# A change to a kernel

A Trainium2 kernel in raw Bass for eight cores. Each change is traced through the code before it is run; then its result is given, and at the end why.

## The inputs

From the reference program:

~~~python
D_MODEL = 1024
BATCH = 8
SEQ = 2048
DEPTH = 1
DEC_BATCH = 128
DEC_SEQ = 1
PAST_LEN = 16384
PAGE_SIZE = 128
D_A = D_MODEL
G_A = 8
D_B = D_MODEL
G_B = 8
DG_B = D_B // G_B
CHUNK = 128
CONV_W = 3
D_FF = 2816
P_DIM = 256
N_IN = 3 * D_A + 2 * D_B + 2 * D_MODEL
EPS = 1e-6
kernel_name = "hybrid_shortconv_gmlp_convffn_step"
def setup_inputs(seed: int = 0) -> dict:
    key = jax.random.key(seed)
    ks = jax.random.split(key, 24)
    f32 = jnp.float32
    def nrm(k, shape, scale):
        return jax.random.normal(k, shape, f32) * scale
    def gain(k, shape):
        return 1.0 + 0.05 * jax.random.normal(k, shape, f32)
    return {
        "x_prompt": nrm(ks[0], (BATCH, SEQ, D_MODEL), 1.0),
        "x_sample": nrm(ks[1], (DEC_BATCH, DEC_SEQ, D_MODEL), 1.0),
        "p_prompt": nrm(ks[2], (DEPTH, BATCH, SEQ, P_DIM), 1.0),
        "p_sample": nrm(ks[3], (DEPTH, DEC_BATCH, DEC_SEQ, P_DIM), 1.0),
        "state_conv_a": nrm(ks[4], (DEPTH, DEC_BATCH, CONV_W - 1, D_A), 1.0),
        "state_conv_ffn": nrm(ks[5], (DEPTH, DEC_BATCH, CONV_W - 1, 2 * D_FF), 1.0),
        "g_mix": gain(ks[6], (DEPTH, D_MODEL)),
        "w_in": nrm(ks[7], (DEPTH, D_MODEL, N_IN), D_MODEL ** -0.5),
        "w_conv_a": nrm(ks[8], (DEPTH, CONV_W, D_A), CONV_W ** -0.5),
        "w_out_a": nrm(ks[9], (DEPTH, D_A, D_MODEL), D_A ** -0.5),
        "g_v": gain(ks[10], (DEPTH, D_B)),
        "w_spatial": nrm(ks[11], (DEPTH, G_B, CHUNK, CHUNK), CHUNK ** -0.5),
        "b_spatial": 1.0 + 0.05 * jax.random.normal(ks[12], (DEPTH, G_B, CHUNK), f32),
        "w_out_b": nrm(ks[13], (DEPTH, D_B, D_MODEL), D_B ** -0.5),
        "w_o": nrm(ks[14], (DEPTH, D_MODEL, D_MODEL), 0.5 * D_MODEL ** -0.5),
        "g_ffn": gain(ks[15], (DEPTH, D_MODEL)),
        "w_up": nrm(ks[16], (DEPTH, D_MODEL, 2 * D_FF), D_MODEL ** -0.5),
        "w_conv_ffn": nrm(ks[17], (DEPTH, CONV_W, 2 * D_FF), CONV_W ** -0.5),
        "w_down": nrm(ks[18], (DEPTH, D_FF, D_MODEL), 0.5 * D_FF ** -0.5),
        "g_ple": gain(ks[19], (DEPTH, D_MODEL)),
        "w_ple_gate": nrm(ks[20], (DEPTH, D_MODEL, D_MODEL), D_MODEL ** -0.5),
        "w_ple": nrm(ks[21], (DEPTH, P_DIM, D_MODEL), P_DIM ** -0.5),
        "g_final": gain(ks[22], (D_MODEL,)),
    }
~~~

## The kernel

This version passes the check below. Parts that the changes do not touch are left out, as marked.

~~~python
import contextlib
import itertools
import numpy as np
import concourse.bass as bass
import concourse.mybir as mybir
from concourse.bass_utils import run_bass_kernel_spmd
F32 = mybir.dt.float32
BF16 = mybir.dt.bfloat16
AF = mybir.ActivationFunctionType
ALU = mybir.AluOpType
D = 1024
SEQ = 2048
NS = 16
DFF = 2816
NIN = 7168
PD = 256
EPS = 1e-6
NCORES = 8
TT = 1040
WB = 1044
NCST = 128 + 56 + 132 + 8
def slab_items():
# ... lines 23 to 44 left out
ITEMS = slab_items()
ITEM_W = {"w256": 256, "w512": 512, "ple": 1024}
ITEM_OFF = list(itertools.accumulate([128 * nk * ITEM_W[kind] for kind, _, _, nk, _ in ITEMS], initial=0))
NWPK = ITEM_OFF[-1]
class Prog:
    ENGS = ("pe", "act", "dve", "pool", "sp")
    def __init__(self):
        self.ops = {e: [] for e in self.ENGS}
        self.ticket = {e: 0 for e in self.ENGS}
        self.pending = {e: False for e in self.ENGS}
        self.last_write = {}
        self.readers = {}
        self.known = {e: {} for e in self.ENGS}
        self.dma_count = {}
# ... lines 59 to 73 left out
        waits = []
# ... lines 75 to 83 left out
    def _register(self, tok, reads, writes):
        for r in reads:
            d = self.readers.setdefault(r, {})
            if d.get(tok[0], 0) < tok[1]:
                d[tok[0]] = tok[1]
        for w in writes:
            self.last_write[w] = tok
            self.readers[w] = {}
    @staticmethod
    def _flat(seq):
        out = []
        for x in seq:
            if isinstance(x, list):
                out.extend(x)
            else:
                out.append(x)
        return out
    def op(self, eng, fn, reads=(), writes=(), signal=True):
        reads = self._flat(reads); writes = self._flat(writes)
        waits = self._deps(eng, reads, writes)
        if signal:
            self.ticket[eng] += 1
            tok = (eng, self.ticket[eng])
            self.pending[eng] = False
        else:
            tok = (eng, self.ticket[eng] + 1)
            self.pending[eng] = True
        self.ops[eng].append((fn, waits, ("eng", eng) if signal else None))
        self._register(tok, reads, writes)
        return tok
    def dma(self, eng, fn, sem, reads=(), writes=(), tok_override=None):
        reads = self._flat(reads); writes = self._flat(writes)
        waits = self._deps(eng, reads, writes)
        self.dma_count[sem] = self.dma_count.get(sem, 0) + 1
        tok = tok_override or (sem, 16 * self.dma_count[sem])
        self.ops[eng].append((fn, waits, ("dma", sem)))
        self._register(tok, reads, writes)
        return tok
    def final_wait(self, eng, toks):
        deps = {}
        for k, v in toks:
            deps[k] = max(deps.get(k, 0), v)
        self.ops[eng].append((None, list(deps.items()), None))
    def sem_names(self):
        names = set(self.ENGS)
        names.update(self.dma_count.keys())
        return sorted(names)
    def emit(self, block, sems):
        engmap = {"pe": block.tensor, "act": block.scalar, "dve": block.vector,
                  "pool": block.gpsimd, "sp": block.sync}
        for e in self.ENGS:
            ops = self.ops[e]
# ... lines 136 to 138 left out
            def body(engine, ops=ops):
                for fn, waits, sig in ops:
                    for k, v in waits:
                        engine.wait_ge(sems[k], v)
                    if fn is None:
                        continue
                    ins = fn(engine)
                    if sig is not None:
                        if sig[0] == "eng":
                            ins.then_inc(sems[sig[1]], 1)
                        else:
                            ins.then_inc(sems[sig[1]], 16)
            engmap[e](body)
class Rot:
    def __init__(self, items):
        self.items = items
        self.i = 0
        self.held = set()
    def get(self, hold=False):
        while True:
            q = self.i % len(self.items)
            self.i += 1
            if q not in self.held:
                break
        if hold:
            self.held.add(q)
        return self.items[q]
    def free(self, res):
        self.held = {q for q in self.held if self.items[q][1] != res}
def bc_mid(ap, reps):
    p = [list(x) for x in ap.ap]
    return bass.AP(ap.tensor, ap.offset, [p[0], [0, reps], p[1]])
def bc_last(ap, reps):
    p = [list(x) for x in ap.ap]
    return bass.AP(ap.tensor, ap.offset, [p[0], p[1], [0, reps]])
def build_program():
    nc = bass.Bass("TRN2", target_bir_lowering=False)
    P = Prog()
    def din(name, shape):
        return nc.dram_tensor(name, list(shape), F32, kind="ExternalInput").ap()
    def dout(name, shape):
        return nc.dram_tensor(name, list(shape), F32, kind="ExternalOutput").ap()
# ... lines 181 to 192 left out
    with es:
        def sb(name, shape, dt):
            return es.enter_context(nc.sbuf_tensor("s_" + name, list(shape), dt))
# ... lines 196 to 209 left out
        cst = sb("cst", [128, NCST], F32)
        idf = cst[:, 0:128]; cols1 = cst[:, 128:184]; wcfT = cst[:, 184:316]; w00 = cst[:, 316:324]
        idb = sb("idb", [128, 128], BF16)
        ones = sb("ones", [128, 128], BF16)
        WsT = sb("WsT", [128, 8, 128], BF16)
        Ds = sb("Ds", [16, 8, 16], BF16)
        bbcw = sb("bbcw", [128, 1024], F32)
        bbc = bbcw[:, :].rearrange("p (j t) -> p j t", j=8)
# ... lines 218 to 233 left out
        PS = es.enter_context(nc.psum_tensor("pq", [128, 4096], F32))
        wideR = Rot([(wides[i], [("wd", i, 0), ("wd", i, 1)]) for i in range(8)])
        xnbR = Rot([(xnbs[i], ("xnb", i)) for i in range(6)])
        class PsRot:
            def __init__(self):
                self.i = 0
                self.held = set()
            def get(self, n=1, hold=False):
                for d in range(16):
                    s = (self.i + d) % 8
                    if s + n <= 8 and not any(b in self.held for b in range(s, s + n)):
                        break
                else:
                    raise RuntimeError("no psum banks")
                self.i = (s + n) % 8
                if hold:
                    self.held.update(range(s, s + n))
                return PS[:, s * 512:(s + n) * 512], [("ps", b) for b in range(s, s + n)]
            def free(self, res):
                for r in res:
                    self.held.discard(r[1])
            def at(self, s, n=1):
                return PS[:, s * 512:(s + n) * 512], [("ps", b) for b in range(s, s + n)]
        psR = PsRot()
        tp_ctr = [0]
        def tp_bank():
            tp_ctr[0] += 1
            return psR.at(6 + tp_ctr[0] % 2)
        stat_ctr = [0]
        def stat():
            i = stat_ctr[0]
            stat_ctr[0] += 1
            assert i < 96
            return i
        def gcols(gi):
            return cols1[:, gi * 8:gi * 8 + 8]
        def wca(tap, j):
            return cols1[:, 32 + tap * 8 + j: 32 + tap * 8 + j + 1]
        def wcf(tap, c):
            return wcfT[:, tap * 44 + c: tap * 44 + c + 1]
        def MM(out, lhsT, rhs, start, stop, reads, writes, signal):
            P.op("pe", lambda e: e.matmul(out, lhsT=lhsT, rhs=rhs, start=start, stop=stop),
                 reads=reads, writes=writes, signal=signal)
        def TP(out, in_, ident, reads, writes, signal):
            P.op("pe", lambda e: e.transpose(out=out, in_=in_, identity=ident), reads=reads, writes=writes, signal=signal)
        def ACTV(out, in_, func, reads, writes, **kw):
            P.op("act", lambda e: e.activation(out=out, in_=in_, func=func, **kw), reads=reads, writes=writes)
        def ACP(out, in_, reads, writes):
            P.op("act", lambda e: e.copy(out=out, in_=in_), reads=reads, writes=writes)
        def TTT(eng, out, in0, in1, op, reads, writes):
            P.op(eng, lambda e: e.tensor_tensor(out=out, in0=in0, in1=in1, op=op), reads=reads, writes=writes)
        def STT(out, in0, scalar, in1, op0, op1, reads, writes):
            P.op("dve", lambda e: e.scalar_tensor_tensor(out=out, in0=in0, scalar=scalar, in1=in1, op0=op0, op1=op1),
                 reads=reads, writes=writes)
        def CPY(eng, out, in_, reads, writes):
            P.op(eng, lambda e: e.tensor_copy(out=out, in_=in_), reads=reads, writes=writes)
        outs_tok = []
        def store(dst, src, sem, src_res):
            outs_tok.append(P.dma("sp", (lambda e: e.dma_start(out=dst, in_=src)), sem, reads=[src_res]))
        def sem_of(res):
            return "st%d" % res[0][1]
        all_items = ITEMS + ITEMS
        NIT = len(all_items)
        class Ring:
            def __init__(self):
                self.next_load = 0
                self.limit = 1
                self.slot_ptr = 0
                self.occupant = [None] * 8
                self.released = set()
                self.item_slot = {}
            def _try_load(self):
                i = self.next_load
                if i >= NIT or i >= self.limit:
                    return False
                kind, w, k0, nk, c0 = all_items[i]
                ns = 2 if kind == "w512" else 1
                s = self.slot_ptr
                if ns == 2 and s % 2 == 1:
                    s = (s + 1) % 8
                for q in range(ns):
                    occ = self.occupant[(s + q) % 8]
                    if occ is not None and occ not in self.released:
                        return False
                width = ITEM_W[kind]
                flat = ring[:, s:s + ns, :].rearrange("p a b -> p (a b)")
                land = flat[:, 0:nk * width]
                dst = land.rearrange("p (k n) -> p k n", k=nk)
                o = ITEM_OFF[i % len(ITEMS)]
                wsrc = wpk_d[o:o + 128 * nk * width].rearrange("(p l) -> p l", p=128)
                res = [("ring", (s + q) % 8) for q in range(ns)]
                P.dma("pool", (lambda e: e.dma_start(out=land, in_=wsrc)), f"wr{s}", writes=res)
                for q in range(ns):
                    self.occupant[(s + q) % 8] = i
                self.item_slot[i] = (dst, res)
                self.slot_ptr = (s + ns) % 8
                self.next_load += 1
                return True
            def prefetch(self):
                while self._try_load():
                    pass
            def release(self, i):
                self.released.add(i)
                self.prefetch()
        R = Ring()
        item_ctr = [0]
        def next_item():
            i = item_ctr[0]
            item_ctr[0] += 1
            R.prefetch()
            assert i in R.item_slot, (i, R.next_load)
            dst, res = R.item_slot[i]
            return i, dst, res
        def load(dst, src, sem, writes, eng="sp", reads=()):
            P.dma(eng, (lambda e: e.dma_start(out=dst, in_=src)), sem, reads=reads, writes=writes)
        def load_h(pss, t, after=()):
            r0 = pss * 1024 + t * 128
            P.dma("sp", (lambda e: e.dma_start(out=h[:, t, :], in_=x_d[r0:r0 + 128, :])), f"xh{t}", reads=after, writes=[("h", t)])
        def load_xst(t):
            r0 = 1024 + t * 128
            P.dma("sp", (lambda e: e.dma_start(out=xst[t], in_=x_d[r0:r0 + 128, :])), f"xq{t}",
                  reads=["R1busy"], writes=[("xst", t)])
        load(cst[:, :], cst_d[:, :], "ldcst", ["cst"], eng="act")
        load_h(0, 0)
        load_h(0, 1)
        P.op("pool", lambda e: e.memset(mhalf[:], -0.5), writes=["mhalf"])
        P.op("pool", lambda e: e.memset(epsc[:, 0:1], EPS), writes=["epsc"])
        P.op("pool", lambda e: e.memset(epsc[:, 1:2], 4.0 * EPS), writes=["epsc"])
        R.prefetch()
        v0r = R.item_slot[0][1]
        for t, after in ((2, [("h", 0)]), (3, v0r), (4, [("h", 1)] + v0r), (5, [("h", 2)]), (6, [("h", 3)]), (7, [("h", 4)])):
            load_h(0, t, after)
        P.op("pool", lambda e: e.memset(ones[:], 1.0 / 1024.0), writes=["ones"])
        P.op("pool", lambda e: e.memset(carry_a[:], 0.0), writes=[("carry_a", j) for j in range(8)])
        ACTV(st_r[:, 95:96], mhalf[:, 0:1], AF.Gelu_apprx_tanh, ["mhalf"], [("rr", 95)])
        CPY("dve", idb[:], idf, ["cst"], ["idb"])
        def load_gain(g):
            load(gbc[:], g.partition_broadcast(128), "ldg", ["gbc"])
        def setup_loads():
            rd = [("vn", 7)]
            load(gbc[:], g_v.partition_broadcast(128), "ldg", ["gbc"], reads=rd)
            stg = [wideR.get(hold=True) for _ in range(2)]
            load(stg[0][0][:, 0:1024], w_spatial[:, :], "ldws", [stg[0][1]])
            load(stg[1][0][:, 0:128], tri_d[:, :], "ldtri", [stg[1][1]])
            load(bbcw[:, :], b_spatial.rearrange("j t -> (j t)").partition_broadcast(128), "ldbb", ["bbc"])
            load(saT[:].rearrange("p s r j -> p (s r j)"), sa_d[:, :], "ldsa", ["saT"])
            load(sfT[:].rearrange("p s r c -> p (s r c)"), sf_d[:, :], "ldsf", ["sfT"])
            load(hs[:].rearrange("p k s -> p (k s)"), xs_d[:, :], "ldxs", ["hs"])
            load(gfbc[:], g_final.partition_broadcast(128), "ldgf", ["gfbc"])
            return stg
        def setup_spatial(stg):
            (ws, wsr), (tr, trr) = stg
            TTT("dve", WsT[:], ws[:, 0:1024].rearrange("p (j t) -> p j t", j=8), bc_mid(tr[:, 0:128], 8), ALU.mult, [wsr, trr], ["WsT"])
            for j in range(8):
                P.op("dve", lambda e, j=j: e.tensor_scalar_mul(out=Ds[:, j, :], in0=idf[0:16, 0:16], scalar1=w00[0:16, j:j + 1]),
                     reads=["cst"], writes=["Ds"])
            wideR.free(wsr)
            wideR.free(trr)
        def sumsq(src, reads, junk, junk_res, rows, scale=1.0 / 32.0):
            si = stat()
            ACTV(junk, src, AF.Square, reads, [junk_res, ("ss", si)], scale=scale, accum_out=st_ss[0:rows, si:si + 1])
            return si
        def rstd_col(si, rows, e4=0):
            ss = st_ss[0:rows, si:si + 1]
            TTT("pool", ss, ss, epsc[0:rows, e4:e4 + 1], ALU.add, [("ss", si), "epsc"], [("ss", si)])
            TTT("pool", st_r[0:rows, si:si + 1], ss, mhalf[0:rows, 0:1], ALU.pow, [("ss", si), "mhalf"], [("rr", si)])
        class TileNorm:
            def __init__(self, src, src_res, rows, col0, tile, gi, dma=True, junk=None, eng="dve"):
                self.src, self.src_res, self.rows, self.col0, self.tile, self.gi = src, src_res, rows, col0, tile, gi
                self.dma, self.junk, self.eng = dma, junk, eng
                self.xb = None
            def take(self):
                if self.xb is None:
                    self.xb, self.xbr = xnbR.get(hold=True)
            def sq(self):
                if self.junk is None:
                    self.take()
                    junk, jres = self.xb, self.xbr
                else:
                    junk, jres = self.junk
                self.si = sumsq(self.src, [self.src_res], junk[0:self.rows, 0:D], jres, self.rows)
                rstd_col(self.si, self.rows, 1 if self.gi else 0)
            def scale(self):
                self.take()
                out, r = self.xb[0:self.rows, :], st_r[0:self.rows, self.si:self.si + 1]
                rd = [self.src_res, ("rr", self.si)]
                if self.dma:
                    STT(out, self.src, r, gbc[0:self.rows, :], ALU.mult, ALU.mult, rd + ["gbc"], [self.xbr])
                    dst = xn[:, :, self.col0:self.col0 + self.rows]
                    P.dma("sp", lambda e: e.dma_start_transpose(out=dst, in_=out), f"tr{self.tile}", reads=[self.xbr], writes=[("xn", self.tile)])
                    xnbR.free(self.xbr)
                elif self.eng == "act":
                    ACTV(out, self.src, AF.Identity, rd, [self.xbr], scale=r)
                else:
                    P.op("dve", lambda e: e.tensor_scalar_mul(out=out, in0=self.src, scalar1=r), reads=rd, writes=[self.xbr])
            def tp(self, bank=None):
                pz, pzr = bank if bank is not None else tp_bank()
                pzb = pz.bitcast(BF16)
                r = self.rows
                for k in range(8):
                    TP(pzb[:, k * r:(k + 1) * r], self.xb[0:r, k * 128:(k + 1) * 128], idb[0:r, 0:r], [self.xbr, "idb"], pzr, k == 7)
                TTT("dve", xn[:, :, self.col0:self.col0 + r], pzb[:, 0:8 * r].rearrange("p (k t) -> p k t", k=8),
                    bc_last(gcols(self.gi), r), ALU.mult, pzr + ["cst"], [("xn", self.tile)])
                xnbR.free(self.xbr)
        class Pipe:
            def __init__(self):
                self.q = []
                self.unscaled = []
            def push(self, tn):
                tn.sq()
                self.scale()
                self.unscaled.append(tn)
                if not tn.dma:
                    self.q.append(tn)
            def scale(self):
                while self.unscaled:
                    self.unscaled.pop(0).scale()
            def pop_tp(self, bank=None):
                self.q.pop(0).tp(bank)
        def xtiles(c0, n):
            return [("xn", t) for t in range(c0 // 128, (c0 + n - 1) // 128 + 1)]
        def proj(pt, ptr, wv, wres, u, src, src_res, c0, n):
            for k in range(8):
                MM(pt[:, 0:n], wv[:, k, u * 128:(u + 1) * 128], src[:, k, c0:c0 + n], k == 0, k == 7, wres + src_res, ptr, k == 7)
        def sample_sq():
            sq, sqr = xnbR.get()
            sq3 = sq[:, 0:8 * NS].rearrange("p (k s) -> p k s", k=8)
            ACTV(sq3, hs[:, :, :], AF.Square, ["hs"], [sqr])
            return sq3, sqr
        def sample_norm(gi, out, sqp, bank):
            sq3, sqr = sqp
            pz, pzr = bank
            for k in range(8):
                MM(pz[:, 0:NS], ones[:], sq3[:, k, :], k == 0, k == 7, [sqr, "ones"], pzr, k == 7)
            P.op("dve", lambda e: e.tensor_scalar_add(out=rsS[:, 0, :], in0=pz[:, 0:NS], scalar1=4.0 * EPS if gi else EPS), reads=pzr, writes=["rsS0"])
            TTT("pool", rsS[:, 1, :], rsS[:, 0, :], mhalf[:, :], ALU.pow, ["rsS0", "mhalf"], ["rsS1"])
            wd, wdr = wideR.get(hold=True)
            t3 = wd[:, 0:8 * NS].rearrange("p (k s) -> p k s", k=8)
            def finish():
                TTT("dve", t3, hs[:, :, :], bc_mid(rsS[:, 1, :], 8), ALU.mult, ["hs", "rsS1"], [wdr])
                dst, dst_res = (t3, [wdr]) if out is None else out
                TTT("dve", dst, t3, bc_last(gcols(gi), NS), ALU.mult, [wdr, "cst"], dst_res)
                wideR.free(wdr)
                return wd, wdr
            return finish
        pipeA = Pipe()
        def A_push(pss, t):
            if pss == 0:
                pipeA.push(TileNorm(h[:, t, :], ("h", t), 128, t * 128, t, 0, dma=False))
            else:
                pipeA.push(TileNorm(xst[t], ("xst", t), 128, t * 128, t, 0, dma=False, eng="act"))
        vit = {}
        v_si = {}
        b_ctr = [0]
        def B_mm(pss, half, t):
            if half not in vit:
                vit[half] = next_item()
            _, wv, wres = vit[half]
            rows = NS if t == 8 else 128
            pz, pzr = psR.at(b_ctr[0] % 6)
            b_ctr[0] += 1
            for k in range(8):
                MM(pz[0:rows, :], xn[:, k, t * 128:t * 128 + rows], wv[:, k, :], k == 0, k == 7, wres + [("xn", t)], pzr, k == 7)
            ACTV(vn3[0:rows, t, half * 512:(half + 1) * 512], pz[0:rows, :], AF.Gelu_apprx_tanh, pzr, [("vn", t)])
            if half == 1:
                jk, jkr = xnbR.get()
                v_si[t] = sumsq(vn3[0:rows, t, :], [("vn", t)], jk[0:rows, :], jkr, rows)
                rstd_col(v_si[t], rows)
        def V_norm(pss, t):
            rows = NS if t == 8 else 128
            si = v_si[t]
            if pss == 1 and t >= 7:
                ob, obr = wideR.get()
                STT(ob[0:rows, 0:D], vn3[0:rows, t, :], st_r[0:rows, si:si + 1], gbc[0:rows, :], ALU.mult, ALU.mult,
                    [("vn", t), ("rr", si), "gbc"], [obr])
                store(cv_d[:, :] if t == 7 else cvs_d[:, :], ob[0:rows, 0:D], sem_of(obr), obr)
            STT(vn3[0:rows, t, :], vn3[0:rows, t, :], st_r[0:rows, si:si + 1], gbc[0:rows, :], ALU.mult, ALU.mult,
                [("vn", t), ("rr", si), "gbc"], [("vn", t)])
        heads = []
        for t in range(8):
            jk, jkr = wideR.get()
            heads.append(TileNorm(h[:, t, :], ("h", t), 128, t * 128, t, 0, dma=False, junk=(jk[:, 0:512].bitcast(BF16), jkr)))
            heads[t].sq()
            if t == 5:
                R.limit = 2
                R.prefetch()
        R.limit = NIT
        R.prefetch()
        heads[0].scale()
        heads[1].scale()
        heads[0].tp()
        heads[1].tp()
        heads[2].scale()
        for t in range(8):
            B_mm(0, 0, t)
            if t + 3 < 8:
                heads[t + 3].scale()
            if t + 2 < 8:
                heads[t + 2].tp()
        stg = setup_loads()
        for t in range(8):
            B_mm(0, 1, t)
        for half in range(2):
            R.release(vit.pop(half)[0])
        for pss in range(2):
            samp = pss == 1
            if samp:
                blocks = [(0, 347), (347, 347), (694, 346)]
            else:
                blocks = [(0, 512), (512, 512)]
            NB = len(blocks)
            ntile = 9 if samp else 8
            vjobs = [8] * (ntile - 8) + list(range(8))
            for jp in range(4):
                ix, wx, wxr = next_item()
                ic, wc, wcr = next_item()
                ib, wb, wbr = next_item()
                for u in range(2):
                    j = jp * 2 + u
                    tx, txr = wideR.get(); cx, cxr = wideR.get()
                    if pss == 0:
                        P.op("pool", lambda e, cx=cx: e.memset(cx[:, 0:2], 0.0), writes=[cxr])
                    else:
                        CPY("pool", cx[:, 0:2], carry_a[:, :, j], [("carry_a", j)], [cxr])
                    for bi, (c0, n) in enumerate(blocks):
                        pX, pXr = psR.get()
                        proj(pX, pXr, wx, wxr, u, xn, xtiles(c0, n), c0, n)
                        ACP(tx[:, c0:c0 + n], pX[:, 0:n], pXr, [txr])
                    for bi, (c0, n) in enumerate(blocks):
                        pC, pCr = psR.get()
                        proj(pC, pCr, wc, wcr, u, xn, xtiles(c0, n), c0, n)
                        TTT("dve", cx[:, 2 + c0:2 + c0 + n], pC[:, 0:n], tx[:, c0:c0 + n], ALU.mult, pCr + [txr], [cxr])
                    CPY("pool", carry_a[:, :, j], cx[:, 1024:1026], [cxr], [("carry_a", j)])
                    ACTV(tx[:, 0:1024], cx[:, 0:1024], AF.Identity, [cxr, "cst"], [txr], scale=wca(0, j))
                    STT(tx[:, 0:1024], cx[:, 1:1025], wca(1, j), tx[:, 0:1024], ALU.mult, ALU.add, [cxr, txr, "cst"], [txr])
                    STT(tx[:, 0:1024], cx[:, 2:1026], wca(2, j), tx[:, 0:1024], ALU.mult, ALU.add, [cxr, txr, "cst"], [txr])
                    if samp:
                        STT(tx[:, 1024:1040], cx[:, 1026:1042], wca(2, j), sacca[:, j, :], ALU.mult, ALU.add,
                            [cxr, "sacca", "cst"], [txr])
                        CPY("pool", saT[:, :, 1, j], cx[:, 1026:1042], [cxr, "saT"], [("saTo", j)])
                    for bi, (c0, n) in enumerate(blocks):
                        pB, pBr = psR.get()
                        proj(pB, pBr, wb, wbr, u, xn, xtiles(c0, n), c0, n)
                        TTT("dve", ab[:, j, c0:c0 + n], pB[:, 0:n], tx[:, c0:c0 + n], ALU.mult, pBr + [txr], [("ab", j, bi)])
                    for _ in range(2 if j >= 1 else 0):
                        if vjobs:
                            V_norm(pss, vjobs.pop(0))
                            if not vjobs:
                                load_gain(g_ffn)
                    if pss == 0 and j == 4:
                        setup_spatial(stg)
                R.release(ix); R.release(ic); R.release(ib)
            for jp in range(4):
                iu, wu, wur = next_item()
                for u in range(2):
                    j = jp * 2 + u
                    tu, tur = wideR.get(); ts_, tsr = wideR.get()
                    for bi, (c0, n) in enumerate(blocks):
                        pU, pUr = psR.get()
                        proj(pU, pUr, wu, wur, u, xn, xtiles(c0, n), c0, n)
                        ACTV(tu[:, c0:c0 + n], pU[:, 0:n], AF.Gelu_apprx_tanh, pUr, [tur])
                    pS, pSr = psR.get(2)
                    for t in range(8):
                        MM(pS[:, t * 128:(t + 1) * 128], vn3[:, t, j * 128:(j + 1) * 128], WsT[:, j, :], True, True,
                           [("vn", t), "WsT"], [pSr[t // 4]], t % 4 == 3)
                    TTT("dve", ts_[:, 0:1024].rearrange("p (a t) -> p a t", a=8), pS.rearrange("p (a t) -> p a t", a=8),
                        bc_mid(bbc[:, j, :], 8), ALU.add, pSr + ["bbc"], [tsr])
                    TTT("dve", us[:, j, 0:1024], ts_[:, 0:1024], tu[:, 0:1024], ALU.mult, [tsr, tur], [("us", j)])
                    if samp:
                        pq, pqr = psR.get()
                        MM(pq[:, 0:NS], vn3[0:NS, 8, j * 128:(j + 1) * 128], Ds[:, j, :], True, True, [("vn", 8), "Ds"], pqr, True)
                        STT(us[:, j, 1024:1040], pq[:, 0:NS], bbc[:, j, 0:1], tu[:, 1024:1040], ALU.add, ALU.mult,
                            pqr + [tur, "bbc"], [("us", j)])
                R.release(iu)
            if pss == 0:
                def wv(o, n):
                    return bc_last(o, n)
                sv = [saT[:, :, r, :].rearrange("p s j -> p j s") for r in range(2)]
# ... lines 612 to 621 left out
                TTT("dve", saccf[:], saccf[:], t23, ALU.add, ["saccf", t2r], ["saccf"])
                CPY("pool", saT[:, :, 0, :], saT[:, :, 1, :], ["saT", "sacca"], ["saT"])
                CPY("pool", sfT[:, :, 0, :], sfT[:, :, 1, :], ["sfT", "saccf"], ["sfT"])
            else:
                store(ca_d[:, :], carry_a[:].rearrange("p r j -> p (r j)"), "stca", [("carry_a", j) for j in range(8)])
                store(cas_d[:, :], saT[:].rearrange("p s r j -> p (s r j)"), "stcas", ["saT"] + [("saTo", j) for j in range(8)])
            P.dma("pool", (lambda e, pss=pss: e.dma_start(out=pT[:, :, 0:1024], in_=p_d[:, :, pss * 1024:(pss + 1) * 1024])),
                  "pl", writes=[("pT", 0)])
            if samp:
                P.dma("pool", (lambda e: e.dma_start(out=pT[:, :, 1024:1040], in_=ps_d[:, :, :])), "pls", writes=[("pT", 2)])
            for ip in range(4):
                iga, wga, wgar = next_item()
# ... lines 634 to 636 left out
                for u in range(2):
                    i = ip * 2 + u
                    for bi, (c0, n) in enumerate(blocks):
                        pGA, pGAr = psR.get(); pGB, pGBr = psR.get(); pYA, pYAr = psR.get(); pYB, pYBr = psR.get()
                        proj(pGA, pGAr, wga, wgar, u, xn, xtiles(c0, n), c0, n)
                        proj(pGB, pGBr, wgb, wgbr, u, xn, xtiles(c0, n), c0, n)
# ... lines 643 to 650 left out
                        STT(tB[:, 0:n], tB[:, 0:n], 1.0, pYB[:, 0:n], ALU.add, ALU.mult, [rb] + pYBr, [rb])
                        TTT("pool", m3[:, i, c0:c0 + n], tA[:, 0:n], tB[:, 0:n], ALU.add, [ra, rb], [("m", i, bi)])
                for it in (iga, igb, ioa, iob):
                    R.release(it)
# ... lines 655 to 658 left out
            for t in range(8):
                mres = [("m", k, bi) for bi, (c0, n) in enumerate(blocks) if c0 < (t + 1) * 128 and c0 + n > t * 128 for k in range(8)]
                pO, pOr = psR.at(2 * (t % 3), 2)
                for half in range(2):
                    _, wv_, wvr = wo[half]
                    for k in range(8):
                        MM(pO[:, half * 512:(half + 1) * 512], m3[:, k, t * 128:(t + 1) * 128], wv_[:, k, :], k == 0, k == 7,
                           wvr + mres, [pOr[half]], k == 7)
                if samp and t == 1:
                    pOs, pOsr = psR.at(7)
                    for i in range(8):
                        _, wv_, wvr = wo[i // 4]
                        for k in range(8):
                            MM(pOs[:, i * NS:(i + 1) * NS], wv_[:, k, (i % 4) * 128:(i % 4 + 1) * 128], m3[:, k, 1024:1040], k == 0, k == 7,
                               wvr + [("m", k2, NB - 1) for k2 in range(8)], pOsr, k == 7)
                STT(h[:, t, :], h[:, t, :], 2.0, pO, ALU.mult, ALU.add, pOr + [("h", t)], [("h", t)])
                pipe.push(TileNorm(h[:, t, :], ("h", t), 128, t * 128, t, 1, dma=t < 6))
                if t == 6:
                    load_gain(g_ple)
# ... lines 678 to 680 left out
                if samp and t == 3:
                    s_fin = sample_norm(1, (xn[:, :, 1024:1040], [("xn", 8)]), sqp, psR.at(7))
                if samp and t == 4:
                    s_fin()
# ... lines 685 to 696 left out
            def up_mm(pp, ppr, wv_, wvr, u, q):
                proj(pp[:, q * 512:(q + 1) * 512], [ppr[q]], wv_, wvr, u, xn, xtiles(q * 512, 512), q * 512, 512)
            def up_conv(pp, ppr, cc):
                acc, accr = wideR.get()
                a = acc[:, 0:1024]
                ACTV(a, pp, AF.Identity, ppr + ["cst"], [accr], scale=wcf(2, cc))
                ACP(carry_f[:, :, cc], pp[:, 1022:1024], ppr + (["corr"] if pss == 1 else []), [("carry_f", cc)])
                STT(a[:, 1:1024], pp[:, 0:1023], wcf(1, cc), a[:, 1:1024], ALU.mult, ALU.add,
                    ppr + [accr, "cst", ("carry_f", cc)], [accr])
                STT(a[:, 2:1024], pp[:, 0:1022], wcf(0, cc), a[:, 2:1024], ALU.mult, ALU.add, ppr + [accr, "cst"], [accr])
                if pss == 1:
                    TTT("dve", a[:, 0:2], a[:, 0:2], corr[:, cc, :], ALU.add, [accr, "corr"], [accr])
                return a, accr
            def up_gate(c, fa, fb):
                def run():
                    ACTV(fa[0], fa[0], AF.Gelu_apprx_tanh, [fa[1]], [fa[1]])
                    TTT("pool", act[:, c, 0:1024], fa[0], fb[0], ALU.mult, [fa[1], fb[1]], [("act", c)])
                return run
            def up_sample(c, wa, war, wb, wbr, u):
                pz, pzr = psR.at(6)
                proj(pz, pzr, wa, war, u, xn, [("xn", 8)], 1024, NS)
                proj(pz[:, NS:2 * NS], pzr, wb, wbr, u, xn, [("xn", 8)], 1024, NS)
                o = sfT[:, 0, 1, c:c + 1]
                dst = bass.AP(o.tensor, o.offset, [[NS * 2 * 44, 128], [22, 2], [88, NS]])
                ACP(dst, pz[:, 0:2 * NS].rearrange("p (a s) -> p a s", a=2), pzr + ["sfT"], [("sfTo", c), ("sfTo", c + 22)])
            npair = 3 if samp else 4
            pair_ctr = [0]
            def new_pair():
                q = pair_ctr[0] % npair
                pair_ctr[0] += 1
                return psR.at(2 * q, 2)
            for cp in range(11):
                ia, wa, war = next_item()
# ... lines 730 to 742 left out
                for o in order:
                    if o == "T6":
                        pipe.pop_tp(psR.at(6 if samp else 7))
                    elif o == "T7":
                        pipe.pop_tp(psR.at(7 if samp else 5))
                    elif o in ("S0", "S1"):
                        u = int(o[1])
# ... lines 750 to 785 left out
            for half in range(2):
                its = [next_item() for _ in range(3)]
                hc = slice(half * 512, (half + 1) * 512)
                for grp in range(2):
                    bk = [psR.at(grp * 4 + q) for q in range(4)]
                    if samp and grp == 1:
                        pHs, pHsr = psR.at(2)
                    for q in range(3):
                        _, wv_, wvr = its[q]
                        lo, hi = q * 8, min(22, q * 8 + 8)
                        for tt in range(4):
                            t = grp * 4 + tt
                            pp, ppr = bk[tt]
                            for c in range(lo, hi):
                                MM(pp, act[:, c, t * 128:(t + 1) * 128], wv_[:, c - lo, :], c == 0, c == 21,
                                   wvr + [("act", c)], ppr + (["R1busy"] if c == 21 else []), c == hi - 1)
                            if q == 2:
# ... lines 803 to 805 left out
                        if samp and grp == 1:
                            for i in range(4):
                                for c in range(lo, hi):
                                    MM(pHs[:, i * NS:(i + 1) * NS], wv_[:, c - lo, i * 128:(i + 1) * 128], act[:, c, 1024:1040],
                                       i == 0 and c == 0, i == 3 and c == 21, wvr + [("act", "s")],
                                       pHsr + (["R1busy"] if c == 21 else []), c == hi - 1)
# ... lines 812 to 814 left out
                        if pss == 0 and half == 0:
                            if (grp, q) == (0, 2):
                                sqp = sample_sq()
                            if (grp, q) == (1, 0):
                                s_fin = sample_norm(0, (xn[:, :, 1024:1040], [("xn", 8)]), sqp, psR.at(0))
                            if (grp, q) == (1, 1):
                                s_fin()
# ... lines 822 to 833 left out
            def y_sq(rec):
                t, tg, tgr = rec
                jk, jkr = xnbR.get()
                si = sumsq(tg[:, 0:D], [tgr], jk[:, :], jkr, 128)
                rstd_col(si, 128, 1)
                return (t, tg, tgr, si)
            def y_out(rec):
                t, tg, tgr, si = rec
                STT(tg[:, 0:D], tg[:, 0:D], st_r[:, si:si + 1], gfbc[:, :], ALU.mult, ALU.mult, [tgr, ("rr", si), "gfbc"], [tgr])
                store(y_d[pss * 1024 + t * 128:pss * 1024 + (t + 1) * 128, :], tg[:, 0:D], sem_of(tgr), tgr)
            def sample_I(i0, i1):
                for i in range(i0, i1):
                    for k in range(8):
                        MM(pIs[:, i * NS:(i + 1) * NS], wg[i // 4][1][:, k, (i % 4) * 128:(i % 4 + 1) * 128], xn[:, k, 1024:1040], k == 0, k == 7,
                           wg[i // 4][2] + [("xn", 8)], pIsr, k == 7)
                    for k in range(2):
                        MM(pIs[:, 128 + i * NS:128 + (i + 1) * NS], wpl[:, k, i * 128:(i + 1) * 128], pT[:, k, 1024:1040], k == 0, k == 1,
                           wplr + [("pT", 2)], pIsr, k == 1)
            def sample_tail():
                tg, tgr = wideR.get()
                ACTV(tg[:, 0:128], pIs[:, 0:128], AF.Tanh, pIsr, [tgr], scale=0.5)
                STT(tg[:, 0:128], tg[:, 0:128], 1.0, pIs[:, 128:256], ALU.add, ALU.mult, [tgr] + pIsr, [tgr])
                TTT("dve", hsf, tg[:, 0:128], hsf, ALU.add, [tgr, "hs"], ["hs"])
                return sample_sq()
            def y_last(tg, tgr, pG, pGr, pE, pEr, t):
# ... lines 859 to 866 left out
                for half in range(2):
# ... lines 868 to 871 left out
                    more, mres = (epsc[:, 1:2], "epsc") if half == 0 else (st_ss[:, si[0]:si[0] + 1], ("ss", si[0]))
                    TTT("pool", ss, ss, more, ALU.add, [("ss", si[half]), mres], [("ss", si[half])])
                TTT("pool", st_r[:, si[1]:si[1] + 1], st_ss[:, si[1]:si[1] + 1], mhalf[:, 0:1], ALU.pow,
                    [("ss", si[1]), "mhalf"], [("rr", si[1])])
                yield
# ... lines 877 to 881 left out
            def pair():
                pr[0] += 1
                return psR.at(2 * ((pr[0] - 1) % 3), 2)
            plus = []
            normed = []
            for t in range(8):
                tr = slice(t * 128, (t + 1) * 128)
                pG, pGr = pair()
                pE, pEr = pair()
# ... lines 891 to 893 left out
                for op, half in ((0, 0), (1, 0), (0, 1), (1, 1)) if last else ((0, 0), (0, 1), (1, 0), (1, 1)):
                    if op == 0:
                        _, wv_, wvr = wg[half]
                        for k in range(8):
                            MM(pG[:, half * 512:(half + 1) * 512], xn[:, k, tr], wv_[:, k, :], k == 0, k == 7, wvr + [("xn", t)], [pGr[half]], k == 7)
                    else:
                        for k in range(2):
                            MM(pE[:, half * 512:(half + 1) * 512], pT[:, k, tr], wpl[:, k, half * 512:(half + 1) * 512], k == 0, k == 1,
                               wplr + [("pT", 0)], [pEr[half]], k == 1)
                if last:
# ... lines 904 to 917 left out
                STT(tg[:, 0:D], tg[:, 0:D], 1.0, pE, ALU.add, ALU.mult, [tgr] + pEr, [tgr])
                TTT("dve" if samp and t >= 4 else "pool", tg[:, 0:D], tg[:, 0:D], h[:, t, :], ALU.add, [tgr, ("h", t)], [tgr])
                plus.append((t, tg, tgr))
                while len(normed) > (0 if samp and t >= 5 else 1):
# ... lines 922 to 925 left out
                if pss == 0 and t > 0:
                    A_push(1, t - 1)
                    if len(pipeA.q) > 2:
                        pipeA.pop_tp(psR.at(7) if t < 5 else None)
                if samp:
                    if t == 0:
                        s_fin = sample_norm(2, (xn[:, :, 1024:1040], [("xn", 8)]), sqp, psR.at(7))
                    if t == 1:
                        s_fin()
                    if t in (2, 3):
                        pIs, pIsr = psR.at(7)
                        sample_I((t - 2) * 4, (t - 2) * 4 + 4)
                    if t == 3:
                        sqp = sample_tail()
                    if t == 4:
                        s_fin = sample_norm(3, None, sqp, psR.at(7))
                    if t == 5:
                        wd, wdr = s_fin()
# ... lines 944 to 970 left out
        sems = {n: es.enter_context(nc.semaphore(n)) for n in P.sem_names()}
# ... lines 972 to 974 left out
_CACHE = {}
def by_channel(a):
    n = a.shape[-1] // 128
    return a.reshape(-1, n, 128).transpose(2, 0, 1).reshape(128, -1)
def by_row(a, rows):
    return a.reshape(128, rows, -1).transpose(1, 2, 0).reshape(rows, -1)
def make_in_maps(x_prompt, x_sample, p_prompt, p_sample, state_conv_a, state_conv_ffn,
                 g_mix, w_in, w_conv_a, w_out_a, g_v, w_spatial, b_spatial, w_out_b, w_o,
                 g_ffn, w_up, w_conv_ffn, w_down, g_ple, w_ple_gate, w_ple, g_final):
    f = lambda a: np.ascontiguousarray(np.asarray(a, dtype=np.float32))
    by = lambda a: by_channel(np.asarray(a, dtype=np.float32))
    cst = np.concatenate([np.eye(128, dtype=np.float32), by(g_mix[0]), by(g_ffn[0]), by(g_ple[0]), by(g_final), by(w_conv_a[0]),
                          by(w_conv_ffn[0]), np.broadcast_to(np.asarray(w_spatial[0], dtype=np.float32)[:, 0, 0], (128, 8))], axis=1)
    ws = {"w_in": w_in, "w_out_a": w_out_a, "w_out_b": w_out_b, "w_o": w_o, "w_up": w_up, "w_down": w_down,
          "w_ple_gate": w_ple_gate, "w_ple": w_ple}
    ws = {n: np.asarray(a[0], dtype=np.float32) for n, a in ws.items()}
    wpk = np.concatenate([ws[n][k0 * 128:(k0 + nk) * 128, c0:c0 + ITEM_W[kind]].reshape(nk, 128, -1).transpose(1, 0, 2).ravel()
                          for kind, n, k0, nk, c0 in ITEMS])
    shared = {
        "g_v": f(g_v[0]), "g_ffn": f(g_ffn[0]), "g_ple": f(g_ple[0]), "g_final": f(g_final), "cst": f(cst), "tri": np.triu(np.ones((128, 128), dtype=np.float32)),
        "wpk": wpk, "w_spatial": f(np.asarray(w_spatial[0]).transpose(2, 0, 1).reshape(128, 1024)), "b_spatial": f(b_spatial[0]),
    }
# ... lines 997 to 1007 left out
def kernel(x_prompt, x_sample, p_prompt, p_sample, state_conv_a, state_conv_ffn,
# ... lines 1009 to 1013 left out
    in_maps = make_in_maps(x_prompt, x_sample, p_prompt, p_sample, state_conv_a, state_conv_ffn,
                           g_mix, w_in, w_conv_a, w_out_a, g_v, w_spatial, b_spatial, w_out_b, w_o,
                           g_ffn, w_up, w_conv_ffn, w_down, g_ple, w_ple_gate, w_ple, g_final)
    res = run_bass_kernel_spmd(nc, in_maps, core_ids=list(range(NCORES)))
    rs_ = res.results
    y_prompt = np.stack([rs_[c]["y"] for c in range(NCORES)])
    y_sample = np.concatenate([rs_[c]["ys"].reshape(128, 8, NS).transpose(2, 1, 0).reshape(NS, D) for c in range(NCORES)])[:, None, :]
# ... lines 1021 to 1029 left out
~~~

## The check

Each version is built for the chip and then run in the instruction-level simulator with its race detector on. The run must end, and the outputs must be finite and agree with the reference within bounds. A version can fail by a data race, a semaphore race, a deadlock, NaN or inf, wrong values, a read of memory that it has not written, or a refusal by the build. The simulator fills memory that was never written with NaN and refuses most reads of bytes that still belong to an earlier tile. The race detector takes semaphore waits and drains, with what follows from them, as order. Queue order serves between TensorE's matmuls and transposes, except in the row-tile case below; on another engine it does not order a compute instruction's write after an earlier compute instruction's read, whatever the distance. It also counts as data races, when nothing orders them, two engines on one PSUM bank and 32-partition quadrant, reads included; two matmuls from different row tiles of one tiling mode into one bank and quadrant; and two Pool instructions in which different Q7 cores both read or both write the same 16 partitions, the cores being counted from each operand's start partition. A wait on an engine's compute instruction covers its earlier compute instructions. Most reads of SBUF or PSUM bytes last written under another tensor's name are refused, padding included.

## Change 1, to the kernel above

~~~diff
--- before.py
+++ after.py
@@ -322,10 +322,15 @@
                 o = ITEM_OFF[i % len(ITEMS)]
                 wsrc = wpk_d[o:o + 128 * nk * width].rearrange("(p l) -> p l", p=128)
                 res = [("ring", (s + q) % 8) for q in range(ns)]
-                P.dma("pool", (lambda e: e.dma_start(out=land, in_=wsrc)), f"wr{s}", writes=res)
+                if i == 0:
+                    for q, wr in ((0, ["v0a"]), (1, res)):
+                        P.dma("pool", (lambda e, q=q: e.dma_start(out=land[:, q * 2048:(q + 1) * 2048], in_=wsrc[:, q * 2048:(q + 1) * 2048])),
+                              "wv0a" if q == 0 else f"wr{s}", writes=wr)
+                else:
+                    P.dma("pool", (lambda e: e.dma_start(out=land, in_=wsrc)), f"wr{s}", writes=res)
                 for q in range(ns):
                     self.occupant[(s + q) % 8] = i
-                self.item_slot[i] = (dst, res)
+                self.item_slot[i] = (dst, res + ["v0a"] if i == 0 else res)
                 self.slot_ptr = (s + ns) % 8
                 self.next_load += 1
                 return True
@@ -360,8 +365,7 @@
         P.op("pool", lambda e: e.memset(epsc[:, 0:1], EPS), writes=["epsc"])
         P.op("pool", lambda e: e.memset(epsc[:, 1:2], 4.0 * EPS), writes=["epsc"])
         R.prefetch()
-        v0r = R.item_slot[0][1]
-        for t, after in ((2, [("h", 0)]), (3, v0r), (4, [("h", 1)] + v0r), (5, [("h", 2)]), (6, [("h", 3)]), (7, [("h", 4)])):
+        for t, after in ((2, ["v0a"]), (3, [("h", 1), "v0a"]), (4, [("h", 2)]), (5, [("h", 3)]), (6, [("h", 4)]), (7, [("h", 5)])):
             load_h(0, t, after)
         P.op("pool", lambda e: e.memset(ones[:], 1.0 / 1024.0), writes=["ones"])
         P.op("pool", lambda e: e.memset(carry_a[:], 0.0), writes=[("carry_a", j) for j in range(8)])
@@ -383,9 +387,9 @@
             return stg
         def setup_spatial(stg):
             (ws, wsr), (tr, trr) = stg
-            TTT("dve", WsT[:], ws[:, 0:1024].rearrange("p (j t) -> p j t", j=8), bc_mid(tr[:, 0:128], 8), ALU.mult, [wsr, trr], ["WsT"])
+            TTT("pool", WsT[:], ws[:, 0:1024].rearrange("p (j t) -> p j t", j=8), bc_mid(tr[:, 0:128], 8), ALU.mult, [wsr, trr], ["WsT"])
             for j in range(8):
-                P.op("dve", lambda e, j=j: e.tensor_scalar_mul(out=Ds[:, j, :], in0=idf[0:16, 0:16], scalar1=w00[0:16, j:j + 1]),
+                P.op("pool", lambda e, j=j: e.tensor_scalar_mul(out=Ds[:, j, :], in0=idf[0:16, 0:16], scalar1=w00[0:16, j:j + 1]),
                      reads=["cst"], writes=["Ds"])
             wideR.free(wsr)
             wideR.free(trr)
@@ -521,8 +525,14 @@
         R.prefetch()
         heads[0].scale()
         heads[1].scale()
+        def warm(n):
+            pw, pwr = psR.at(5)
+            for q in range(n):
+                MM(pw[:, 0:128], ones[:], idb[:], True, True, ["ones", "idb"], pwr, q == n - 1)
         heads[0].tp()
+        warm(18)
         heads[1].tp()
+        warm(18)
         heads[2].scale()
         for t in range(8):
             B_mm(0, 0, t)
~~~

### Trace

1. The diff, in order.
 - `_try_load`: item 0 arrives by two Pool DMAs, columns 0:2048 (resource "v0a", semaphore "wv0a") and 2048:4096 (resources `res`, semaphore "wr0"). Its `item_slot` resources gain "v0a".
 - `load_h` chain at the start: h2 waits on "v0a", h3 on h1 and "v0a", h4 to h7 on h2 to h5. `v0r` is gone.
 - `setup_spatial`: the `WsT` product and the eight `Ds` scalings move from DVE to Pool.
 - `warm(18)` twice: PE matmuls of `ones` by `idb` into columns 0:128 of PSUM bank 5.

2. Does the split load cover the item exactly? Item 0 is taken by `B_mm` as `wv[:, k, :]` for k 0..7 and 512 columns, so nk*width = 8*512 = 4096. It is w512, with ns = 2 and s = 0; a slot holds 2048 elements, the size of one w256 item with nk = 8. q=0 moves columns 0:2048 of `land` from 0:2048 of `wsrc`, and q=1 moves 2048:4096. Both sides are laid out (p l) with l = k*512+n, so k 0..3 come first and k 4..7 second. The lambda binds q; `land` and `wsrc` belong to that one call. Every byte is written once.

3. Does the consumer wait for both halves? `(dst, res + ["v0a"] if i == 0 else res)` parses as a pair whose second member is `res + ["v0a"]`. `B_mm` reads `wres + [("xn", t)]`, so PE depends on (wv0a, 16) and (wr0, 16). Each semaphore has one DMA in flight. In the second pass the index is `len(ITEMS)`, not 0, so wv0a only ever gets 16. The later loads into slots 0 and 1 write ("ring",0) and ("ring",1), whose readers include the PE matmuls; those had waited on both halves. The next wr0 increment therefore follows the first wait.

4. Can the h chain stall or leave a wait ambiguous? `R.prefetch()` with limit 1 issues both halves on Pool before `load_h(0, 2, ...)`, with only memsets in front. SP waits wv0a >= 16, loads h2, waits h1 and loads h3, then h2, h3, h4, h5 in turn. Nothing on Pool waits for SP before these halves, so no cycle arises. New readers are xh3 on h1 up to xh7 on h5. In the first pass `STT(h[:, t, :]...)` on h1 must wait xh3 >= 16. A reload of h3 raises xh3 to 32, but it must follow h3's own STT, later on DVE than h1's. The wait therefore sees only the first increment.

5. Are the Pool operands legal? `WsT`, the wide buffers, `idf` and `w00` are all SBUF; none is PSUM. The product has three-dimensional patterns stepping one row in dim 0, with zero-step broadcast later. `tensor_scalar_mul` takes a [16,1] pointer scalar from `cst`, at partitions 0:16. Every operand starts at partition 0, so the Q7 cores serve the same partitions in every operand. The `Ds` writes are eight disjoint 16-column blocks. The dtypes are the same ones DVE used.

6. Do the inputs exist, and does Pool hang there? `[wsr, trr]` flattens to the wide resources, giving waits on ldws and ldtri; "cst" gives ldcst. Those SP loads sit behind `rd = [("vn", 7)]`, at that point written by ACT in half 0 of `B_mm`, long before j = 4. The ring loads before it on Pool wait only for earlier PE work and for the earlier loads of their slots. PE reads `WsT` after the convolution loop through its "WsT" dependency, and `Ds` in the second pass. No loop closes.

7. Does Pool overwrite a wide buffer it is still reading? This is the sharp point, since Pool now reads the staging and also issues `memset(cx[:, 0:2])`. The eight heads advance the rotation to 8; staging holds slots 0 and 1. (tx, cx) are (2,3), (4,5), (6,7), (2,3), (4,5) for j = 0..4. Freed after j = 4, the rotation gives (6,7) for j = 5 and (0,1) for j = 6. `V_norm` takes none in pass 0. So at j = 6 the memset writes columns 0:2 of slot 1, which the product read as `tr[:, 0:128]`. Queue order on Pool does not order this, and whether `_deps` adds a same-engine wait is not printed.

8. Other lines must then order it. At j = 5 Pool's memset of cx in slot 7 is issued after the product. The DVE `TTT("dve", cx[:, 2 + c0...` writes the same `cxr`, so it waits for that memset's ticket, and a wait on an engine's compute instruction covers its earlier compute instructions, the product included. Then Pool's `CPY("pool", carry_a[:, :, j], cx[:, 1024:1026], ...)` at j = 5 reads `cxr` and waits for DVE. The j = 6 memset is behind that wait on Pool's queue. The chain product → memset j5 → DVE → CPY j5 → memset j6 closes the question. Slot 0 at j = 6 is written by ACT as tx, which waits on the Pool reader of `wsr`.

9. Is bank 5 free at the warm-up? `tp_bank` returns 7 then 6 for the first two transposes, whose DVE reads touch only those banks. `b_ctr` starts at 0, so bank 5 is next written by `B_mm` at t = 5, with start True at k = 0. Nobody reads the warm values. Only TensorE touches the bank until then, in queue order, with full 128-row matmuls and no row tiles. Operands: `ones` by the Pool memset and `idb` by the DVE copy, both recorded earlier. Operand shapes [128,128] by [128,128] give 128 columns, within a bank.

10. Are the warm signals balanced? Only q = 17 signals; the other 17 take ticket+1, the same form as `proj`. `heads[0].tp` ends signalled at k = 7, and no other PE op falls inside a group. The shared ticket is thus always raised by the last matmul. The semaphore total grows by one.

11. Weighing: the split load, the h chain and the warm matmuls each close on printed dependencies. The riskiest new access is the Pool read of `tr` against the later Pool memset of slot 1; it is closed by the j = 5 DVE write of `cx` and the Pool carry copy waiting on it. What remains is the unprinted body of `_deps` and the builder's acceptance of the Pool scalar form. The forecast is that the version ends with correct values.

Verdict before the run: it passes the check (chance of passing: 90 in 100).

### Result

The version passed the check.

## Why change 1 passed

A near version failed with a semaphore race:

~~~text
SemaphoreRace: SP (I-11614) waits for semaphore $139 wr0 >= 16, which can be met by Pool (I-10550) (incremented it to 16) and also by Pool (I-10551) (incremented it to 32): on hardware the wait may pass after either.
~~~

From that version to this one:

~~~diff
--- before.py
+++ after.py
@@ -326,10 +326,10 @@
                     for q, wr in ((0, ["v0a"]), (1, res)):
                         P.dma("pool", (lambda e, q=q: e.dma_start(out=land[:, q * 2048:(q + 1) * 2048], in_=wsrc[:, q * 2048:(q + 1) * 2048])),
-                              f"wr{s}", writes=wr)
+                              "wv0a" if q == 0 else f"wr{s}", writes=wr)
                 else:
                     P.dma("pool", (lambda e: e.dma_start(out=land, in_=wsrc)), f"wr{s}", writes=res)
                 for q in range(ns):
                     self.occupant[(s + q) % 8] = i
-                self.item_slot[i] = (dst, res)
+                self.item_slot[i] = (dst, res + ["v0a"] if i == 0 else res)
                 self.slot_ptr = (s + ns) % 8
                 self.next_load += 1
~~~

The easiest place to break is SP's pacing of the `h` loads. The two halves of item 0 are two Pool DMAs with no wait between them, and `load_h(0, 2, ["v0a"])` makes SP wait for the first half alone.

In the near version both halves count on `wr0`, so "v0a" means `wr0 >= 16` while the second DMA takes the same semaphore to 32. The message names that: SP (I-11614) can be satisfied by Pool I-10550 or I-10551. The Trainium skill's DMA page gives the reason: engines finish independently, so two DMAs in flight can mix their increments. The line `"wv0a" if q == 0 else f"wr{s}"` gives each half its own count.

That split comes with `res + ["v0a"]`. With one semaphore, PE's wait for 32 covered both halves; with two, `res` names only the second, so without the addition the first four k slices would carry no wait on `wv0a`, their own half's semaphore (not run).

The near SP wait only paces loads of `x_d` into `h` and reads no ring bytes, so its early passing would by itself likely shift timing, not data (not run on a chip).

The `setup_spatial` move is kept right by the j = 5 chain: DVE's write of `cx` waits for Pool's memset, and Pool's `carry_a` copy waits for that write, before the j = 6 memset.

The trace in hindsight. The forecast was right. Step 3 decided it, with step 4: one DMA per semaphore at the first waits, and PE depending on both `wv0a` and `wr0`. Steps 7 and 8 also recount: staging in wide slots 0 and 1, (6,7) at j = 5, (0,1) at j = 6. One slip is in step 10: "The semaphore total grows by one" holds for each `warm(18)` call, and with two calls the PE total grows by two, which changes no order.

The result settles the open doubts of step 11 for the simulator: the builder accepts `tensor_scalar_mul` with a pointer scalar on Pool, and the unseen `_deps` body yields adequate waits. Step 4's claim about the reload of h3 concerns a call in left-out lines, but the `("h", t)` dependency it relies on is printed.

To carry over. When one DMA is split in two and something waits for the first part alone, check that the parts count on separate semaphores, or that the second part's increments are ordered after that wait or after the first part's increments, and that what every consumer of the whole now waits for covers both.
